# A change to a kernel

A Trainium2 kernel in raw Bass. Each change is traced through the code before it is run; then its result is given, and at the end why.

## The inputs

From the reference program:

~~~python
D_MODEL = 1024
BATCH = 1
SEQ = 512
DEPTH = 2
N_HEADS = 16
HEAD_DIM = 64
A_HEADS = 8
B_HEADS = 8
MOBA_BLOCK = 256
MOBA_TOPK = 3
MOBA_Q_CHUNK = 64
IDX_HEADS = 16
IDX_DIM = 64
DSA_TOPK_MAX = 256
DSA_Q_CHUNK = 128
DILATED_PATTERNS = ((128, 1), (512, 4), (2048, 16))
REL_BUCKETS = 32
REL_MAX_DIST = 128
D_FF = 2816
CONV_WIDTH = 3
RMS_EPS = 1e-6
DEPTH_2 = 1
CTX_LEN = 256
GRID_W = 64
BRANCH_WIDTH = 512
N_BRANCH = 3
A_KV_HEADS = 2
WINDOW = 128
B_KV_HEADS = 2
C_HEADS = 4
C_DK = 128
C_DV = 128
CHUNK = 64
BLOCK = 128
CONV_W = 3
ROPE_THETA = 10000.0
AXIS_ROPE_DIM = HEAD_DIM // 2
N_MOD = 6
EPS = 1e-6
NEG_BIG = -1e30
PROJ_SIZES = (A_HEADS * HEAD_DIM, A_KV_HEADS * HEAD_DIM, A_KV_HEADS * HEAD_DIM,
              B_HEADS * HEAD_DIM, B_KV_HEADS * HEAD_DIM, B_KV_HEADS * HEAD_DIM,
              C_HEADS * C_DK, C_HEADS * C_DK, C_HEADS * C_DK, C_HEADS * C_DV, C_HEADS * C_DV,
              N_BRANCH * D_MODEL)
PROJ_WIDTH = sum(PROJ_SIZES)
def setup_inputs(seed=0):
    out = dict(first_inputs(seed))
    for name, value in second_inputs(seed + 1).items():
        if name != "x":
            out[name + "_2"] = value
    return out
def setup_inputs(seed=0):
    import zlib
    import numpy as np
    out = dict(_drawn_inputs(seed))
    spreads = {}
    factors = {'idx_k_norm': 4.696,
     'attn_norm': 2.96,
     'final_norm': 2.809,
     'ctx_2': 4.4,
     'b_mod_2': 2.826,
     'norm_mix_2': 7.284,
     'norm_ffn_2': 9.971,
     'sink_a_2': 8.0,
     'qn_b_2': 8.0,
     'kn_b_2': 8.0,
     'gn_c_2': 8.0,
     'b_dw_2': 23.633}
    for name, (base, spread) in spreads.items():
        noise = np.random.default_rng([zlib.crc32(name.encode()), seed]).standard_normal(out[name].shape)
        drawn = base * np.exp(spread * noise) if base else spread * noise
        out[name] = jnp.asarray(drawn.astype(out[name].dtype))
    for name, factor in factors.items():
        out[name] = (out[name] * factor).astype(out[name].dtype)
    return out
~~~

## The kernel

This version passes the check below. Parts that the changes do not touch are left out, as marked.

~~~python
import math
from contextlib import ExitStack
import numpy as np
import concourse.bass as bass
from concourse import mybir
F = mybir.dt.float32
R = mybir.dt.float32r
U8 = mybir.dt.uint8
ALU = mybir.AluOpType
ACT = mybir.ActivationFunctionType
AX = mybir.AxisListType
S = 512
D = 1024
KD = 8
# ... lines 15 to 83 left out
    def up(self, step, by=1):
        self.n += by
        self.value[step] = self.n
        return self.sem, by
    def at(self, step):
        return self.sem, 0 if self.counting else self.value[step]
# ... lines 90 to 97 left out
        self.do, self.seen = do, {}
    def wait_ge(self, sem, value):
        if self.seen.get(id(sem), 0) < value:
            self.do.wait_ge(sem, value)
            self.seen[id(sem)] = value
# ... lines 103 to 106 left out
def build_in(nc, t, out, ctx):
# ... lines 108 to 127 left out
    bank = [psum[:, i * 512:i * 512 + 512] for i in range(8)]
# ... lines 129 to 136 left out
    XT = sb("XT", [128, KD, S])
# ... lines 138 to 153 left out
    hf = [sb(f"hf{i}", [128, S]) for i in range(2)]
# ... lines 155 to 167 left out
    mix_at = top[0]
    mixH = sb("mixH", [128, 8, S], R)
    mixL = sb("mixL", [128, 8, S], R)
    qT = sb("qT", [128, 3, S])
    kT = sb("kT", [128, 3, S])
    vR = sb("vR", [128, 3, 4, 128])
    kiT = Sp[:, 1, :]
    wiR = sb("wiR", [128, 4, 16])
    rsT = sb("rsT", [128, 4, 16])
    sco = [None] + [sb(f"sco{i}", [128, 128 * (i + 1)]) for i in range(1, 4)]
    m8 = sb("m8", [128, 8])
    qiS = [sb(f"qi{c}", [128, 2, 384], R, at=mix_at + 3072 * c) for c in range(8)]
    kiH, kiL = [sb(f"ki{x}", [128, S], R, at=mix_at + 24576 + 2048 * (x == "L")) for x in "HL"]
    rl, wit = Pr, Sp[:, 0, :]
    top[0] = mark1
    gH = sb("gH", [128, HALF, S], R)
    gL = sb("gL", [128, HALF, S], R)
    cv = [sb(f"cv{i}", [128, S]) for i in range(2)]
    cg_ = [sb(f"cg{i}", [128, S]) for i in range(2)]
    sg = [sb(f"sg{i}", [128, S]) for i in range(2)]
    cbc1 = sb("cbc1", [128, D])
    ctx_at = top[0]
    mjunk = sb("mjunk", [128, D])
    ctxT = sb("ctxT", [128, KD, CTX], at=ctx_at)
    top[0] = ctx_at + 8192
    cbc = [sb("cbc0", [128, D]), cbc1]
    mbuf = [sb(f"mbuf{i}", [128, D]) for i in range(4)]
    rc = sb("rc", [128, CTX])
    hx = [sb(f"hx{i}", [128, CTX]) for i in range(2)]
    wHx, wLx = [[sb(f"w{x}x{i}", [128, D], R, at=mark1 + (HALF * S * 4, 0)[i == 2] + 6144 + 4096 * (2 * (i % 2) + (x == "L")))
                 for i in range(3)] for x in "HL"]
    ssum_g = hf[1]
    scaled = {"v": hf[0], "g": hf[1]}
    hc_at = mark1 + 2 * HALF * S * 4
    hcH = sb("hcH", [128, KD, CTX], R, at=hc_at)
    hcL = sb("hcL", [128, KD, CTX], R, at=hc_at + 8192)
    top[0] = mark1
    mixed2 = sb("mixed2", [128, 8, S])
    yc_at = top[0]
    yc = sb("yc", [128, 4, S])
    mark3 = top[0]
    zc = [sb(f"zc{i}", [128, 768]) for i in range(2)]
    vc = sb("vc", [128, 768])
    qts = [sb("qt0", [128, S])]
    mark4 = top[0]
    assert mark4 + 9216 <= hc_at
    aqT = sb("aqT", [128, 4, S])
    nothing = sb("nothing", [128, 1])
    top[0] = hc_at + 16384
    SP = sb("SP", [128, 2, 2, 769])
    PU_at = top[0]
    PU = sb("PU", [128, 12, 128])
    bqT = sb("bqT", [128, 4, S])
    akT, bkT = [sb(f"{x}kT", [128, 768], at=yc_at + 2048 + 3072 * i) for i, x in enumerate("ab")]
    avR, bvR = [[sb(f"{x}{i}", [128, 3, 128], at=tails[2 * (x == "bvR") + i]) for i in range(2)]
# ... lines 223 to 228 stand in the diff
    rr = ssum
    hsq = {"kx": sq[0][:], "kc": ssum[:, 0:CTX], "q": sq[0][:]}
    hrs = {"kx": sq[1][:], "kc": ssum[:, CTX:2 * CTX], "q": sq[1][:]}
    top[0] = mark4
    kdT = [sb(f"kdT{d}", [128, 5, 128]) for d in range(2)]
    kd1 = sb("kd1", [128, 640])
    f6 = sb("f6", [128, 2, 4])
    assert top[0] <= hc_at
    top[0] = hc_at + 16384
    t6_0 = sb("t6_0", [128, 768])
    PS = sb("PS", [128, 1536 + 128], at=top[0])
    top[0] += 6144
    t6 = [t6_0, sb("t6_1", [128, 768])]
    kcc = sb("kcc", [128, 1536 + 128], at=top[0])
    top[0] += 6144
    kd = [sb("kd0", [128, 640]), kd1]
    qts.append(sb("qt1", [128, S]))
    hf_pair = sb("hf_pair", [128, 2, S], at=hf_at)
    X = [hf_pair] + [sb(f"X{i}", [128, 2, S]) for i in (1, 2)]
    scT = in_blocks(ssum[:, :])
    sq_pair = sb("sq_pair", [128, 2, S], at=sq_at)
    st8 = [sb(f"st{i}", [128, 3, 128], at=tails[i]) for i in range(3)]
    lmask = sb("lmask", [128, 8, 128], U8, at=tails[5])
    vr = [sb(f"vr{i}", [128, 3, 128], at=tails[6 + i]) for i in range(2)]
    yHs = [sb(f"yH{i}", [128, 4, S], R, at=x) for i, x in enumerate((hc_at, mark3, mark4))]
    yL = sb("yL", [128, 12, S], R, at=mark1)
    acc1 = sb("acc1", [128, S], at=mark3 + 8192)
    assert mark3 + 8192 + 2048 <= mark4
    hcG = sb("hcG", [128, 4, S], at=hc_at + 8192)
    top[0] = hc_at + 16384
    mH = sb("mH", [128, KD, S], R)
    mLs = [sb(f"mL{k}", [128, S], R) for k in range(7)] + [sb("mL7", [128, S], R, at=hc_at + 8192)]
    gt, tmp = sq, hf
    accs = [ssum[:], acc1[:], XT[:, 0, :], XT[:, 1, :], ssum[:], acc1[:], hcG[:, 1, :], hcG[:, 2, :]]
    def yH(c):
        return yHs[c // 4][:, c % 4, :]
    def gate_at(n):
        return XT[:, n, :] if n < 7 else XT[:, 7, :] if n == 11 else hcG[:, n - 7, :]
    def state(d, c):
        n_ = 4 * d + c
        return st8[n_ // 3][:, n_ % 3, :]
    def mask(m):
        return lmask[:, m:m + 1, :].to_broadcast([128, 4, 128])
    def pair_of(x, m, a, step):
        b_ = LEVELS[m]
        both = x[:, a:a + 2 * step].rearrange("p (u m) -> p u m", u=2)[:, :, 0:S]
        return both.rearrange("p u (n r) -> p u n r", r=2 * b_)[:, :, :, 0:b_]
    def lower_upper(x, m):
        return pair_of(x, m, 0, 768 + LEVELS[m])
    def upper_lower(x, m):
        return pair_of(x, m, LEVELS[m], 768 - LEVELS[m])
    def middle(m):
        b_ = LEVELS[m]
        both = PS[:, b_ - 1:b_ - 1 + 2 * 769].rearrange("p (u m) -> p u m", u=2)[:, :, 0:S:2 * b_]
        return both.unsqueeze(3).to_broadcast([128, 2, S // (2 * b_), b_])
# ... lines 284 to 298 left out
    d_x, d_cn, d_sm, d_sm0 = several("d_x", 4), signal("d_cn"), signal("d_sm"), signal("d_sm0")
# ... lines 300 to 304 left out
    d_rope, d_park, d_back = several("d_rope", 2), signal("d_park"), several("d_back", 4)
    w_hi, w_lo, gemm = signal("w_hi"), signal("w_lo"), signal("gemm")
    ev_a, ev_v = signal("ev_a"), signal("ev_v")
    eps_s, x_s, sq_s, ss_v, ss_p, tot = (signal(x) for x in ("eps_s", "x_s", "sq_s", "ss_v", "ss_p", "tot"))
# ... lines 309 to 316 left out
    at_s, at_bz, at_i, at_m, at_x, at_r, at_p, at_t, at_c, at_pv, at_fh, at_low = (
# ... lines 318 to 325 left out
    rp_u, rp_c, rp_d, d_rot = signal("rp_u"), signal("rp_c"), signal("rp_d"), several("d_rot", 2)
# ... lines 327 to 337 left out
    at = {u: n for n, u in enumerate(units)}
# ... lines 339 to 423 left out
    def ac_scale(ac, z, n, to=rs):
# ... lines 425 to 459 left out
    def pe_last_tiles(pe, z, key, ns, high, low, ready):
        for t in range(2):
            for m in (6, 7):
                n = ns[m - 6]
                if t == 0:
                    pe.wait_ge(*low_at(n))
                    pe.wait_ge(*x_s.at((key, m - 3)))
                elif m == 6:
                    pe.wait_ge(*x_s.at((key, 5)))
                else:
                    pe.wait_ge(*x_s.at((key, 6, 0)))
# ... lines 471 to 479 left out
    def ve_half_tile(ve, key, n, m, t, scale):
# ... lines 481 to 483 left out
        ve.do.scalar_tensor_tensor(x_, bank[tile_banks[m, t]][:, tokens(t)], scale, x_, ALU.mult,
                                   ALU.add).then_inc(*x_s.up((key, m) if t else (key, m, 0)))
    def ve_half_norm(ve, k, t):
        if k >= 2:
            ve.wait_ge(*hl_v.at(("ffn2", k - 2, t)))
        ve.do.scalar_tensor_tensor(hf[k % 2][:, tokens(t)], xt(k)[:, tokens(t)], gf[:, k:k + 1], rs[:, tokens(t)], ALU.mult,
                                   ALU.mult).then_inc(*hf_s.up(("ffn2", k, t)))
    def ac_half_high(ac, k, t):
        ac.wait_ge(*hf_s.at(("ffn2", k, t)))
        ac.do.activation(hH[:, k, tokens(t)], hf[k % 2][:, tokens(t)], ACT.Identity,
                         bias=shift_f(k)).then_inc(*hh_s.up(("ffn2", k, t)))
    def ve_half_low(ve, k, t):
        ve.wait_ge(*hh_s.at(("ffn2", k, t)))
        ve.do.scalar_tensor_tensor(hL[:, k, tokens(t)], hf[k % 2][:, tokens(t)], shift_f(k),
# ... lines 498 to 515 left out
    def xt(k):
        return XT[:, k, :]
    def sp_begin(sp):
        def x_tiles(i):
            sp.do.dma_start(XT[:, 2 * i:2 * i + 2, :], t["xT"][:, 2 * i:2 * i + 2, :]).then_inc(*d_x[i].up(0, 16))
# ... lines 521 to 544 left out
    def ac_begin(ac):
# ... lines 546 to 549 left out
        for k in range(KD):
            ac.wait_ge(*d_x[k // 2].at(0))
# ... lines 552 to 558 left out
    def ve_begin(ve):
# ... lines 560 to 564 left out
        for k in range(KD):
            ve.wait_ge(*d_x[k // 2].at(0))
# ... lines 567 to 599 left out
    def evicted(x):
# ... lines 601 to 606 left out
        if x.kind == "wo":
            return x_s.at(((x.name, x.half), x.c))
# ... lines 609 to 640 left out
    def pe_fill(pe, layer):
        def turn(x):
            pe.wait_ge(*ev_a.at(x.n))
            for i in range(4):
                ins = pe.do.transpose(x.bank[:, i * 128:i * 128 + 128], hf[x.c % 2][:, i * 128:i * 128 + 128], ident)
# ... lines 646 to 675 left out
    def ac_fill(ac, layer):
        def turn(x):
            ac.wait_ge(*vt_mm.at((layer, x.c)))
            if x.c >= 3:
                ac.wait_ge(*at_pv.at((attn[layer].key, x.c - 3)))
# ... lines 681 to 685 left out
        for x in fill[layer]:
# ... lines 687 to 701 left out
            elif x.kind == "v":
# ... lines 703 to 707 left out
                ac.do.activation(hf[x.c % 2][:], x.bank, ACT.Copy).then_inc(*ev_a.up(x.n))
            ac_high(ac, x.n + 3)
            if x.kind == "wo" and x.half == 1:
                z = f"ffn{layer}"
                ac.wait_ge(*x_s.at(((x.name, 1), x.c)))
# ... lines 713 to 794 left out
    def ve_index_factors(ve):
# ... lines 796 to 801 left out
        ve.do.scalar_tensor_tensor(hf[0][64:80, :], bank[0][64:80, :], 0.25, rs[64:80, :], ALU.mult,
                                   ALU.mult).then_inc(*ev_v.up((k, "w")))
        ve.wait_ge(*ev_v.at((k, "w")))
        ve.do.tensor_tensor(turned(wit[64:80, :]), in_blocks(hf[0][64:80, :]), in_blocks(rs[64:80, :]),
# ... lines 806 to 851 left out
    def ve_index(ve, n):
# ... lines 853 to 855 left out
        for u in range(2):
            h = 2 * c + u
            w_ = wiR[:, i, h:h + 1]
            if h == 0:
                ve.do.tensor_scalar(sco[i][:], rl[:, n % 2, u, :W], w_, None, ALU.mult).then_inc(*sc_acc.up((n, u)))
            else:
                ve.wait_ge(*sc_acc.at((n, 0) if u else (last_item(n), 1)))
                ve.do.scalar_tensor_tensor(sco[i][:], rl[:, n % 2, u, :W], w_, sco[i][:], ALU.mult,
# ... lines 864 to 887 left out
        if g:
            blocks, runs = [0, 1, 2, 3, 4, 5] if u == 0 else [4, 5, 0, 1, 2, 3], [2, 2, 2]
        else:
            blocks = [b for b in (i - 1, i) if b >= 0] + [4, 5] + [b for b in (i + 1,) if b < 4]
            runs = [len(blocks[:blocks.index(4)]), 2] + [1] * (i < 3)
        return blocks, (1024 if u == 0 else 1920 if g == 0 and i == 0 else 1792), runs
    def wide_issue(s):
        if wide_at(s)[0]:
            return [(u, r) for r in range(3) for u in range(2)]
        runs = [(u, r) for r in range(len(wide_parts(s, 0)[2])) for u in range(2)]
        runs.remove((0, runs[-1][1]))
        return runs + [(0, runs[-1][1])]
    def wide_width(s):
        return 128 * len(wide_parts(s, 0)[0])
    def wide_groups(s):
        every = [(u, k) for u in range(2) for k in range(len(wide_parts(s, u)[0]))]
        return [every[n:n + 4] for n in range(0, len(every), 4)]
    wide_turns = [(s, n) for s in range(wide_n) for n in range(len(wide_groups(s)))]
    def v_rows(g, b):
        return (avR, bvR)[g][b // 3][:, b % 3, :]
    def pe_wide_turn(pe, s, n):
        k = wide_turns.index((s, n))
        if k >= 2:
            pe.wait_ge(*at_c.at(("wide", *wide_turns[k - 2])))
        else:
            pe.wait_ge(*ev_a.at(unit2("q", 0, 0)))
        pe.wait_ge(*at_p.at(("wide", s, 1)))
        for e, (u, x) in enumerate(wide_groups(s)[n]):
            c_ = 1 + 128 * x
            ins = pe.do.transpose(bank[5 + k % 2][:, e * 128:e * 128 + 128], SP[:, s % 2, u, c_:c_ + 128], ident)
        ins.then_inc(*at_t.up(("wide", s, n)))
    def pe_wide(pe):
        for s in range(wide_n + 2):
            if s < wide_n:
                g, c, i = wide_at(s)
                if s:
                    pe.wait_ge(*at_m.at(("wide", s - 1, 1)))
                else:
                    pe.wait_ge(*ev_a.at(unit2("q", 0, 2)))
                pe.wait_ge(*rp_d.at(("q", g, c)))
                pe.wait_ge(*rp_d.at(("k", g)))
                if g:
                    pe.wait_ge(*hn_x.at("kc"))
                else:
                    pe.wait_ge(*ev_a.at((at["win", 4], "ctx")))
                for u, r in wide_issue(s):
                    blocks, at0, runs = wide_parts(s, u)
                    n_, r0 = sum(runs[:r]), 64 * u
                    w_, b, o = 128 * runs[r], blocks[n_], at0 + 128 * n_
                    if u == 0 and o >= 1536:
                        pe.wait_ge(*at_b.at(("wide", s)))
                    ins = pe.do.matmul(psum[:, o:o + w_], (aqT, bqT)[g][r0:r0 + 64, c, i * 128:i * 128 + 128],
                                       (akT, bkT)[g][r0:r0 + 64, b * 128:b * 128 + w_], start=True, stop=True)
                    if (u, r) == (1, 0):
                        ins.then_inc(*at_b.up(("wide", s)))
# ... lines 943 to 950 stand in the diff
                pe.wait_ge(*t6_c.at((g, 0)))
                pe.wait_ge(*t6_c.at((g, 1)))
                pe.wait_ge(*ev_a.at(unit2("q", 1, 0)))
                pe.wait_ge(*at_c.at(("wide", q, len(wide_groups(q)) - 1)))
                parts = [wide_parts(q, u)[0] for u in range(2)]
                nb = len(parts[0])
                for k in range(nb):
# ... lines 958 to 964 stand in the diff
                pe_wide_turn(pe, s - 1, 1)
            yield
            if 1 <= s <= wide_n:
                for n in range(2, len(wide_groups(s - 1))):
                    pe_wide_turn(pe, s - 1, n)
            yield
    def ac_wide_turn(ac, s, n):
# ... lines 972 to 980 stand in the diff
            if s < wide_n:
                g, c, i = wide_at(s)
# ... lines 983 to 992 stand in the diff
                ac_wide_turn(ac, s - 1, 1)
            yield
            if 1 <= s <= wide_n:
                for n in range(2, len(wide_groups(s - 1))):
                    ac_wide_turn(ac, s - 1, n)
            if s == wide_n:
                ac.wait_ge(*at_t.at(("wide", s - 2, 2)))
                ac_forget(ac, 0, 0)
            if s >= 2 and (s - 2) % 4 == 3:
                q = s - 2
                g, c, _ = wide_at(q)
                ac.wait_ge(*at_pv.at(("wide", q)))
                for key in [("q", 1, i) for i in range(4)] if g else [("k", 0), ("k", 1)]:
                    rotated(ac, key)
                    ac.wait_ge(*rp_c.at(key))
                ac.do.activation(mixed2[:, 4 * g + c, :], bank[7], ACT.Copy).then_inc(*at_fh.up(("wide", q // 4)))
            yield
    def ve_wide(ve):
        for s in range(wide_n + 2):
            if s < wide_n:
                g, c, i = wide_at(s)
                W = wide_width(s)
                ve.wait_ge(*at_s.at(("wide", s)))
                ve.wait_ge(*d_band.at(0))
                if s >= 2:
                    ve.wait_ge(*at_t.at(("wide", s - 2, len(wide_groups(s - 2)) - 1)))
                else:
                    ve.wait_ge(*t6_mm.at(1))
                for u in range(2):
                    h = 8 * g + 2 * c + u
                    sink = sc1[:, 40 + c + 4 * u:41 + c + 4 * u]
                    if g == 0:
                        ve.do.tensor_copy(SP[:, s % 2, u, 0:1], sink).then_inc(*at_i.up(("wide", s, u)))
                    bias = nothing[:, 0:1].to_broadcast([128, W]) if g else band[:, 128:640] if i == 0 else band[:, 0:W]
                    o = wide_parts(s, u)[1]
                    ve.do.tensor_tensor_reduce(SP[:, s % 2, u, 1:1 + W], psum[:, o:o + W], bias, 1.0, BIG if g else sink,
                                               ALU.add, ALU.min, mn[:, h:h + 1, i]).then_inc(*at_m.up(("wide", s, u)))
            yield
            if s < wide_n:
                g, c, i = wide_at(s)
                W = wide_width(s)
                h = 8 * g + 2 * c
                ve.wait_ge(*at_x.at(("wide", s, 0)))
                ve.wait_ge(*at_x.at(("wide", s, 1)))
                dcol = den[:, h:h + 2, i]
                ve.do.reciprocal(dcol, dcol).then_inc(*at_r.up(("wide", s)))
                ve.wait_ge(*at_r.at(("wide", s)))
                for u in range(2):
                    p_ = SP[:, s % 2, u, 1:1 + W]
                    ve.do.tensor_scalar(p_, p_, den[:, h + u:h + u + 1, i], None, ALU.mult).then_inc(*at_p.up(("wide", s, u)))
            elif s == wide_n:
                ve.wait_ge(*at_t.at(("wide", s - 2, 2)))
                ve_forget(ve, 0, 0)
            yield
    def beside(steps, more, late=0):
# ... lines 1048 to 1071 left out
    def pe_pairs(pe, a):
        for s in range(35):
# ... lines 1074 to 1093 left out
            if (p := a.end_of(s - 2)) is not None:
# ... lines 1095 to 1103 left out
                ins.then_inc(*at_pv.up((a.key, p)))
# ... lines 1105 to 1118 left out
    def ac_pairs(ac, a):
        for s in range(35):
# ... lines 1121 to 1131 left out
            if (p := a.end_of(s - 2)) is not None:
                ac.wait_ge(*at_pv.at((a.key, p)))
                ac.do.activation(in_blocks(mixH[:, p, :]), turned(bank[7]), ACT.Copy).then_inc(*at_fh.up((a.key, p)))
            if 1 <= s <= 32:
# ... lines 1136 to 1138 left out
                if q % 4 == 0 and q:
                    ac.wait_ge(*at_pv.at((a.key, q // 4 - 1)))
# ... lines 1141 to 1236 left out
    def x_before(key, m):
# ... lines 1238 to 1240 left out
        if key[1]:
            return x_s.at(((key[0], 0), m))
        if key[0] == "wo0":
            return d_x[m // 2].at(0)
        return x_s.at(((("dn0", 1) if key[0] == "wo1" else mix[key[0]]), m))
    def ve_add(ve, key, m, b, n):
        ve.wait_ge(*gemm.at(n))
        ve.wait_ge(*x_before(key, m))
        ve.do.tensor_tensor(xt(m), b, xt(m), ALU.add).then_inc(*x_s.up((key, m)))
# ... lines 1250 to 1294 left out
    def ffn_free(lane, layer):
        if layer == 0:
            lane.wait_ge(*gemm.at(at["wo0", 15]))
            lane.wait_ge(*at_pv.at(("E0", 7)))
            lane.wait_ge(*at_low.at(("E0", 7)))
            lane.wait_ge(*at_bz.at(("E0", 30, 1)))
        elif layer == 1:
            lane.wait_ge(*gemm.at(at["wo1", 15]))
            lane.wait_ge(*at_pv.at(("C1", 7)))
            lane.wait_ge(*at_low.at(("C1", 7)))
        else:
            lane.wait_ge(*gemm.at(at["wout", 7]))
            lane.wait_ge(*m_l.at(7))
            lane.wait_ge(*x_s.at(("wout", 7)))
    def pe_ffn(pe, layer):
        up, down, z = f"up{layer}", f"dn{layer}", normed[layer]
# ... lines 1311 to 1314 left out
        for half in range(2):
            for j in range(HALF):
                n = half * HALF + j
                for what, u, b in (("v", n, j % 2), ("g", 22 + n, 2 + j % 2)):
# ... lines 1319 to 1325 left out
                    elif layer == 2:
                        pe.wait_ge(*x_s.at(("wout", 7)))
                    elif what == "v":
                        pe.wait_ge(*at_m.at((attn[layer].key, 31, 1)))
                    else:
                        pe.wait_ge(*x_s.at(((f"wo{layer}", 1), 7)))
# ... lines 1332 to 1336 left out
            for m in range(8):
                if layer == 2 and half == 1 and m >= 6:
                    continue
                if m >= 3:
                    pe.wait_ge(*x_s.at(((down, half), m - 3)))
                elif half == 1:
                    pe.wait_ge(*x_s.at(((down, 0), (6, 7, 5)[m])))
                else:
                    pe.wait_ge(*(x_s.at(("wout", (6, 7, 5)[m])) if layer == 2 else at_low.at((attn[layer].key, 7))))
# ... lines 1346 to 1365 left out
    def pe_end_sums(pe):
# ... lines 1367 to 1369 left out
        pe.wait_ge(*x_s.at((("dn1", 1), 5)))
        pe.wait_ge(*sgv.at("sum"))
        pe.do.matmul(bank[6], C("ones"), ssum_g[:], start=True, stop=False)
    def pe_last_sums(pe):
        pe.wait_ge(*sgv.at("last"))
        pe.do.matmul(bank[6], C("ones"), hf[0][:], start=False, stop=True).then_inc(*rr_mm.up(0))
# ... lines 1376 to 1398 left out
    def ac_ffn(ac, layer):
        up, down, z = f"up{layer}", f"dn{layer}", normed[layer]
# ... lines 1401 to 1404 left out
        else:
            ac_half_scale(ac, z, 0)
            ac.wait_ge(*x_s.at(("wout", 6)))
            ac_half_square(ac, z, 6, 1)
            for k in range(KD):
                ac_half_high(ac, k, 0)
                if k == 2:
                    ac.wait_ge(*x_s.at(("wout", 7)))
# ... lines 1413 to 1417 left out
        for half in range(2):
# ... lines 1419 to 1456 left out
            for m in range(8):
                if layer == 2 and half == 1 and m >= 6:
                    ac.wait_ge(*x_s.at(((down, 1), m, 0)))
# ... lines 1460 to 1465 left out
                if half == 1:
                    ac.wait_ge(*x_s.at(((down, 1), m)))
                    if layer == 1:
# ... lines 1469 to 1472 left out
                        elif m < 7:
# ... lines 1474 to 1477 left out
                            ac.do.activation(hf[0][:], xt(m), ACT.Square, scale=gain).then_inc(*sg2.up(m))
# ... lines 1479 to 1492 left out
    def ve_ffn(ve, layer, scale=None):
        up, down, z = f"up{layer}", f"dn{layer}", normed[layer]
# ... lines 1495 to 1514 left out
        for half in range(2):
            for j in range(HALF):
                n = half * HALF + j
                q = j % 2
                for what, u, b, dst in (("v", n, q, cv), ("g", 22 + n, 2 + q, cg_)):
# ... lines 1520 to 1529 left out
                    for i, (off, tap) in enumerate(taps):
                        w_ = M(cw, tap * 44 + u, tap * 44 + u + 1)
# ... lines 1532 to 1534 left out
                        ve.do.scalar_tensor_tensor(to, of, w_, to, ALU.mult, ALU.add).then_inc(
# ... lines 1536 to 1538 left out
            for m in range(8):
# ... lines 1540 to 1547 left out
                else:
                    ve.wait_ge(*gemm.at(n))
                    ve.wait_ge(*x_before((down, half), m))
                    ve.do.scalar_tensor_tensor(xt(m), bank[4 + m % 3], scale(m), xt(m), ALU.mult,
                                               ALU.add).then_inc(*x_s.up(((down, half), m)))
                if not (layer == 1 and half == 1 and m == 7):
                    ve_low(ve, n + 3)
                if half == 1 and layer == 1 and 0 < m < 7:
# ... lines 1556 to 1558 left out
                    ve.do.tensor_tensor(ssum_g[:], ssum_g[:], hf[0][:], ALU.add).then_inc(*sgv.up(m))
# ... lines 1560 to 1567 left out
                elif half == 1 and layer == 1 and m == 7:
                    ve.wait_ge(*x_s.at(((down, 1), 7)))
                    ve.wait_ge(*gain_e.at(1))
                    ve.do.scalar_tensor_tensor(hf[0][:], xt(7), sc1[:, 57:58], xt(7), ALU.mult, ALU.mult).then_inc(*sgv.up("last"))
# ... lines 1572 to 1613 left out
        up, down = f"up{layer}", f"dn{layer}"
# ... lines 1615 to 1632 left out
    def ffn0_done(lane):
        lane.wait_ge(*gemm.at(at["dn0", 15]))
        lane.wait_ge(*gl_s.at((0, 1, HALF - 1)))
        lane.wait_ge(*x_s.at((("dn0", 1), 7)))
# ... lines 1637 to 1640 left out
    def ready_x(ve, key):
        return lambda k: ve.wait_ge(*x_s.at((key, k)))
# ... lines 1643 to 1662 left out
    def rope_temp(key):
        return hf[ropes2.index(key) % 2]
# ... lines 1665 to 1670 left out
    def rope_to(key):
        return (akT, bkT)[key[1]][:, 0:S] if key[0] == "k" else (aqT, bqT)[key[1]][:, key[2], :]
# ... lines 1673 to 1713 left out
        ac.do.activation(factor, b, ACT.Ln, scale=1.0 / 64, bias=eps_t[:, 0:1]).then_inc(*hn_ln.up(key))
# ... lines 1715 to 1717 left out
        ac.do.activation(factor, factor, ACT.Exp, scale=-0.5).then_inc(*hn_rs.up(key))
# ... lines 1719 to 1742 left out
    def pe_block2(pe):
        ns = [unit2(*x) for x in front2]
        pe.wait_ge(*up_s.at((1, 21, "g")))
        for i, n in enumerate(ns):
            pe.wait_ge(*low_at(n))
            if i == 2:
                pe.wait_ge(*x_s.at((("dn1", 1), 7)))
# ... lines 1750 to 1782 left out
    def ac_evict2(ac, kind, g, c):
# ... lines 1784 to 1789 left out
        to_ctx = vtmp[g][:, S:768] if kind == "v" else (akT, bkT)[g][:, S:]
# ... lines 1791 to 1798 left out
        ac.do.activation(qtmp[c], bank[b], ACT.Copy, scale=(-0.125, 1.0)[g]).then_inc(*ev_a.up(n))
    def ac_block2(ac):
# ... lines 1801 to 1807 left out
        for k in range(KD):
            ac.wait_ge(*hf_s.at(("mix2", k)))
            ac.do.activation(hH[:, k, :], hf[k % 2][:], ACT.Identity, bias=shift_x(k)).then_inc(*hh_s.up(("mix2", k)))
# ... lines 1811 to 1829 left out
    def ve_block2(ve):
# ... lines 1831 to 1840 left out
        ve.wait_ge(*bl.at("gmf"))
        def part_low(k):
            ve.wait_ge(*hh_s.at(("mix2", k)))
            ve.do.scalar_tensor_tensor(hL[:, k, :], hf[k % 2][:], shift_x(k), hH[:, k, :].bitcast(F), ALU.add,
                                       ALU.subtract).then_inc(*hl_v.up(("mix2", k)))
        for k in range(KD):
            ve.wait_ge(*x_s.at((("dn1", 1), k)))
            if k >= 2:
                ve.wait_ge(*hl_v.at(("mix2", k - 2)))
            ve.do.scalar_tensor_tensor(hf[k % 2][:], xt(k), sc1[:, 48 + k:49 + k], rr[:], ALU.mult,
                                       ALU.mult).then_inc(*hf_s.up(("mix2", k)))
            if k:
                part_low(k - 1)
        part_low(KD - 1)
        for y in front2:
            ve_low(ve, unit2(*y) + 3)
        ve_rope(ve, ("k", 0))
        ve_turn6(ve, 0, [y[:, :, :] for y in avR], 4, 5)
        ve_low(ve, unit2("v", 1, 0) + 3)
        ve_turn6(ve, 1, [y[:, :, :] for y in bvR], 4, 5)
        ve_low(ve, unit2("q", 0, 0) + 3)
        ve_rope(ve, ("q", 0, 0))
        ve_low(ve, unit2("q", 0, 1) + 3)
        ve_head(ve, "kx")
        ve_head(ve, "kc")
        ve_stream(ve, 0, 3)
        ve_rope(ve, ("q", 0, 1))
        ve_rope(ve, ("k", 1))
        ve_low(ve, unit2("q", 0, 2) + 3)
        ve_stream(ve, 3, 6)
        ve_rope(ve, ("q", 0, 2))
        ve_low(ve, unit2("q", 0, 3) + 3)
    def ve_stream(ve, a, b):
        ve.wait_ge(*rs_s.at("end1"))
        for k in range(a, b):
            ve.do.scalar_tensor_tensor(xt(k), xt(k), M("final", k, k + 1), rs[:], ALU.mult,
                                       ALU.mult).then_inc(*x_s.up(("fin1", k)))
    def po_block2(po):
        ffn1_done(po)
        for key in ropes2:
            po_rope(po, key)
    def sp_block2(sp):
        ffn1_done(sp)
        sp.wait_ge(*hl_v.at(("ctx", 7)))
        sp.do.dma_start(ropes[0][:], t["ropes"][:, 0, :]).then_inc(*d_rope[0].up(0, 16))
        sp.do.dma_start(ropes[1][:], t["ropes"][:, 1, :]).then_inc(*d_rope[1].up(0, 16))
        sp.do.dma_start(band[:], t["band"]).then_inc(*d_band.up(0, 16))
        for i, y in enumerate(front2 + units2):
            sp_raw(sp, unit2(*y) + 6)
            if i == 1:
                sp_rope(sp, ("k", 0))
            elif i in (3, 4):
                sp_rope(sp, ("q", 0, i - 3))
            elif i == 5:
                sp_rope(sp, ("k", 1))
# ... lines 1896 to 1907 stand in the diff
            if c == 0:
                pe.wait_ge(*rs_ln.at("end1"))
            else:
                pe.wait_ge(*ev_a.at(unit2("q", 1, c - 1) if c > 1 else unit2("q", 0, 1)))
            for i, _ in enumerate(pe_steps(pe, unit2("q", 1, c), [h_part(pe, "mix2", bank[0 if c else 7])], 2)):
                if c:
                    pe_query_tick(pe, c - 1, i)
                yield
    def pe_query_tick(pe, c, i):
        if i == 1:
            pe.wait_ge(*(hn_ln.at(("q", 1, c - 1)) if c else ev_a.at(unit2("q", 0, 3))))
            pe_head_sum(pe, ("q", 1, c))
    def ac_queries(ac):
        for c in range(4):
            for i in range(4):
                if i == 3:
                    ac_query(ac, 1, c, 0 if c else 7)
                    ac.wait_ge(*ev_a.at(unit2("q", 1, c)))
                    ac.wait_ge(*hn_mm.at(query_before(("q", 1, c))))
                    ac_head_square(ac, ("q", 1, c))
                    ac_high(ac, unit2("q", 1, c) + 3)
                elif c:
                    ac_query_tick(ac, c - 1, i)
                yield
    def ac_query_tick(ac, c, i):
        if i == 1:
            ac.wait_ge(*hn_x.at(query_before(("q", 1, c))))
            ac_head_log(ac, ("q", 1, c))
            ac_head_factor(ac, ("q", 1, c))
    def ve_queries(ve):
        for c in range(4):
            for i in range(4):
                if c == 0 and i == 1:
                    ve_rope(ve, ("q", 0, 3))
                elif c:
                    ve_query_tick(ve, c - 1, i)
                if i == 0 and c:
                    ve_low(ve, unit2("q", 1, c - 1) + 3)
                if i == 0 and c in (1, 2):
                    ve_stream(ve, 5 + c, 6 + c)
                yield
    def ve_query_tick(ve, c, i):
        if i == 2:
            ve_head(ve, ("q", 1, c))
        elif i == 3:
            ve_rope(ve, ("q", 1, c))
    def g_begin(lane):
        lane.wait_ge(*at_pv.at(("wide", wide_n - 1)))
        lane.wait_ge(*at_fh.at(("wide", wide_n // 4 - 1)))
        lane.wait_ge(*at_p.at(("wide", wide_n - 1, 1)))
    def g_order():
        out_ = [("ticks", 0, 2), ("sc", 0, 0), ("fa", 0, 1), ("fb", 0, 0), ("ticks", 0, 2), ("fv", 0, 1), ("sc", 0, 1),
                ("silu", 0), ("ke", 0, 0), ("kd", 0, 0), ("fb", 0, 1), ("ke", 0, 1), ("kd", 0, 1), ("ticks", 0, 4), ("v6", 0),
                ("ticks", 0, 99)]
        for h in range(4):
# ... lines 1963 to 1998 left out
        return bank[1] if gate_of[n] in (0, 2, 4, 5, 6, 7, 9, 11) else bank[0]
    def fill_units(h):
        gates = [(at[gate_unit(n)], "g") for n in range(*EARLY[h])]
        return g_units(0) + gates if h == 0 else gates + g_units(h) if h < 4 else gates
    gate_of = {at[gate_unit(n)]: n for n in range(N_EARLY)}
    def bank_reader(n, b):
        every = [x for h in range(5) for x in fill_units(h)]
        for p, what in reversed(every[:[x[0] for x in every].index(n)]):
            if what in "fbv" and b:
                return ev_a.at((p, "ctx"))
            if (what == "g" and gate_bank(p) is bank[1]) == (b == 1):
                return ev_a.at(p)
        return None
    def g_unit_before(n):
        every = [x for h in range(5) for x in fill_units(h)]
        i = [x[0] for x in every].index(n)
        return every[i - 1] if i else None
    def g_read(n, what):
        return ev_a.at(n if what in "qsg" else (n, "ctx"))
    def pe_heads(pe, h):
        if h == 0:
            yield from pe_queries(pe)
            pe.wait_ge(*ev_a.at(unit2("q", 1, 3)))
        for n, what in fill_units(h):
            if (p := bank_reader(n, 1 if what == "g" and gate_bank(n) is bank[1] else 0)) is not None:
                pe.wait_ge(*p)
            if what == "f" and h == 0:
                pe.wait_ge(*hn_ln.at(("q", 1, 3)))
            if what in "qs":
                for i, _ in enumerate(pe_steps(pe, n, [h_part(pe, "mix2", bank[0])], 2)):
                    if what == "q" and h == 0:
                        pe_query_tick(pe, 3, i)
                    yield
            elif what == "g":
                yield from pe_steps(pe, n, [h_part(pe, "mix2", gate_bank(n))], 1)
            else:
                yield from pe_steps(pe, n, [h_part(pe, "mix2", bank[0]), c_behind(pe, bank_reader(n, 1))], 1)
    def c_behind(pe, before):
        high, low, o, ready = c_part(pe, bank[1][:, :CTX])
        def ready_too(k):
            ready(k)
            if k == 0:
                if before is not None:
                    pe.wait_ge(*before)
        return high, low, o, ready_too
    def ac_heads(ac, h):
        if h == 0:
            yield from ac_queries(ac)
        for n, what in fill_units(h):
            for k in range(3 if what in "qs" else 7):
                if what == "q" and h == 0:
                    ac_query_tick(ac, 3, k)
                if k == 1 and h and n != fill_units(h)[0][0]:
                    ac_high(ac, n + 2)
                yield
# ... lines 2054 to 2060 stand in the diff
                    ac.wait_ge(*g_ty.at(2))
                ac.do.activation(gate_at(gate_of[n]), gate_bank(n), ACT.Copy).then_inc(*ev_a.up(n))
            elif what in "qs":
                if what == "q" and h >= 2:
                    ac.wait_ge(*g_o.at(h - 2))
                elif what == "s" and h == 0:
                    ac.wait_ge(*rp_c.at(("q", 1, 3)))
                ac.do.activation(qts[h % 2][:] if what == "q" else yc[:, h, :], bank[0],
                                 ACT.Silu if h else ACT.Copy).then_inc(*ev_a.up(n))
            else:
                if h and what == "v":
                    ac.wait_ge(*t6_mm.at(("h", h - 1)))
                elif h:
                    ac.wait_ge(*g_fv.at((h - 1, "fb".index(what), 1)))
                dst = {"f": zc[0], "b": zc[1], "v": vc}[what]
                ac.do.activation(dst[:, 0:S], bank[0], ACT.Copy).then_inc(*ev_a.up(n))
                ac.do.activation(dst[:, S:768], bank[1][:, :CTX], ACT.Copy).then_inc(*ev_a.up((n, "ctx")))
            if n != rest_unit(h) and (h == 0 or n == at[gate_unit(N_EARLY - 1)]):
                ac_high(ac, n + 3)
            yield
    def ve_heads(ve, h):
        if h == 0:
            yield from ve_queries(ve)
        for n, what in fill_units(h):
            for k in range(4 if what in "qs" else 8):
                if what == "q" and h == 0:
                    ve_query_tick(ve, 3, k)
                if h and k == 2 and n != fill_units(h)[0][0]:
                    ve_low(ve, n + 2)
                if h == 0 and k == 0:
                    ve_low(ve, (unit2("q", 1, 3) if what == "q" else g_unit_before(n)[0]) + 3)
                if k == (3 if what in "qs" else 7) and n == at[gate_unit(N_EARLY - 1)]:
                    ve_low(ve, n + 3)
                yield
    def ticks(gens, make, lane, h, n):
        if h not in gens:
            gens[h] = make(lane, h)
        for _ in range(n):
            next(gens[h], None)
    def z_done(lane, h, d):
        lane.wait_ge(*ev_a.at((at["win", (16, 20)[d] + h], "ctx")))
    def tail_bank(h):
        return bank[3]
    def pe_tail(pe, h):
        pe.wait_ge(*hn_s.at(("t", h)))
        pe.wait_ge(*g_cp.at((h, 7)))
        pe.do.matmul(tail_bank(h), C("ones"), sq[0][:], start=True, stop=True).then_inc(*hn_mm.up(("t", h)))
    def ac_tail_square(ac, h):
        ac.wait_ge(*g_o.at(h))
# ... lines 2110 to 2116 stand in the diff
        ac.wait_ge(*hn_mm.at(("t", h)))
        if h:
            ac.wait_ge(*g_tz.at(h - 1))
        ac.do.activation(rs[:], tail_bank(h), ACT.Ln, scale=1.0 / 128, bias=eps_t[:, 0:1]).then_inc(*hn_ln.up(("t", h)))
        ac.wait_ge(*hn_ln.at(("t", h)))
        ac.do.activation(rs[:], rs[:], ACT.Exp, scale=-0.5).then_inc(*hn_rs.up(("t", h)))
    def ve_tail(ve, h):
        ve.wait_ge(*hn_rs.at(("t", h)))
        if h < 3:
            ve.do.tensor_tensor(rs[:], XT[:, 7, :], rs[:], ALU.mult).then_inc(*g_ty.up(h))
        else:
            ve.do.scalar_tensor_tensor(rs[:], bank[2], M("gn"), rs[:], ALU.mult, ALU.mult).then_inc(*g_ty.up(h))
    def po_tail(po, h):
        po.wait_ge(*g_ty.at(h))
        po.wait_ge(*silu_at(h, "s"))
        po.do.tensor_tensor(yc[:, h, :], yc[:, h, :], rs[:], ALU.mult).then_inc(*g_tz.up(h))
    def ac_split(ac, c):
        ac.do.activation(yH(c), branch(c), ACT.Copy).then_inc(*y_h.up(c))
    def ve_split(ve, c):
        ve.wait_ge(*y_h.at(c))
        ve.do.tensor_tensor(yL[:, c, :], branch(c), yH(c).bitcast(F), ALU.subtract).then_inc(*y_lv.up(c))
    def branch(c):
        return mixed2[:, c, :] if c < 8 else yc[:, c - 8, :]
    def ac_sigmoid(ac, n):
        ac.wait_ge(*ev_a.at(at[gate_unit(n)]))
        ac.do.activation(gate_at(n), gate_at(n), ACT.Sigmoid).then_inc(*m_g.up(MERGE[n]))
    def ac_forget(ac, h, d):
        z_done(ac, h, d)
        ac.do.activation(t6[d][:], zc[d][:], ACT.Abs).then_inc(*g_fa.up((h, d, 0)))
        ac.wait_ge(*g_fa.at((h, d, 0)))
        ac.do.activation(t6[d][:], t6[d][:], ACT.Exp, scale=-1.0).then_inc(*g_fa.up((h, d, 1)))
        ac.wait_ge(*g_fa.at((h, d, 1)))
        ac.do.activation(t6[d][:], t6[d][:], ACT.Ln, bias=1.0).then_inc(*g_fa.up((h, d, 2)))
    def ve_forget(ve, h, d):
        ve.wait_ge(*g_fa.at((h, d, 2)))
        z_done(ve, h, d)
        if h:
            ve.wait_ge(*g_dk.at((h - 1, 7)))
            ve.wait_ge(*g_ke.at((h - 1, d)))
            ve.wait_ge(*g_qe.at(h - 1))
            ve.wait_ge(*g_fe.at((h - 1, d, 1)))
        lf = prefix(d, 0, 768)
        ve.do.scalar_tensor_tensor(lf, zc[d][:], 0.0, t6[d][:], ALU.min, ALU.subtract).then_inc(*g_fv.up((h, d, 0)))
        ve.wait_ge(*g_fv.at((h, d, 0)))
        ve.do.tensor_tensor(t6[d][:], lf, zc[d][:], ALU.subtract).then_inc(*g_fv.up((h, d, 1)))
    def ve_scan(ve, h, d):
        ve.wait_ge(*g_fv.at((h, d, 1)))
        def along(a, b, keep, before, tell):
            x = prefix(d, a, b)
            x = x[:, ::-1] if d else x
            ve.do.tensor_tensor_scan(x, keep, x, before, ALU.mult, ALU.add).then_inc(*g_sc.up((h, d, tell)))
        along(*((0, 256), (256, 512))[d], C("fresh"), 0.0, 0)
        along(*((256, 512), (0, 256))[d], C("fresh"), 0.0, 1)
        along(*((512, 640), (640, 768))[d], C("ones"), 0.0, 2)
        ve.wait_ge(*g_sc.at((h, d, 2)))
# ... lines 2172 to 2420 left out
    def pe_merge(pe):
# ... lines 2422 to 2443 left out
        for m in range(2, 6):
            if m >= 3:
                pe.wait_ge(*x_s.at(("wout", m - 3)))
# ... lines 2447 to 2454 left out
    def ac_merge(ac):
# ... lines 2456 to 2477 left out
        for m in range(6):
            ac_high(ac, at["wout", m] + 3)
            ac.wait_ge(*x_s.at(("wout", m)))
# ... lines 2481 to 2483 left out
        for m in (6, 7):
            ac_high(ac, at["wout", m] + 3)
            ac.wait_ge(*x_s.at(("wout", m, 0)))
            ac_half_square(ac, "ffn2", m, 0)
        ac_high(ac, at["up2", 23])
    def ve_merge(ve):
# ... lines 2490 to 2515 left out
        for m in range(6):
# ... lines 2517 to 2519 left out
            ve.do.scalar_tensor_tensor(xt(m), bank[4 + m % 3], modT[:, 16 + m, 0:1], xt(m), ALU.mult,
                                       ALU.add).then_inc(*x_s.up(("wout", m)))
# ... lines 2522 to 2548 left out
    def sp_merge(sp):
        for n, (m, br) in enumerate(MERGE):
# ... lines 2551 to 2553 left out
            if n in (10, 12, 14):
# ... lines 2555 to 2557 left out
                sp.do.dma_start(XT[:, 2 * i:2 * i + 2, :], t["park"][:, 2 * i:2 * i + 2, :]).then_inc(*d_back[i].up(0, 16))
            elif n == 18:
                sp.wait_ge(*m_l.at(3))
                sp.do.dma_start(XT[:, 0:2, :], t["park"][:, 0:2, :]).then_inc(*d_back[0].up(0, 16))
# ... lines 2562 to 2579 left out
    def scalar_program(ac):
# ... lines 2581 to 2594 left out
        for m in (6, 7):
            ac.wait_ge(*x_s.at((("dn2", 1), m)))
# ... lines 2597 to 2602 left out
    def vector_program(ve):
# ... lines 2604 to 2616 left out
        for t in range(2):
# ... lines 2618 to 2626 left out
            for a, b in last_stores if t else ():
                ve.wait_ge(*fin_g.at(b - 1))
                x_ = XT[:, a:b, tokens(t)]
# ... lines 2630 to 2645 left out
    def sync_program(sp):
# ... lines 2647 to 2657 left out
        for k in range(0, KD, 2):
            sp.wait_ge(*fin_s.at((k + 1, 0)))
            sp.do.dma_start(out[:, k:k + 2, tokens(0)], XT[:, k:k + 2, tokens(0)]).then_inc(*d_out.up((k, 0), 16))
        for a, b in last_stores:
            sp.wait_ge(*fin_s.at((b - 1, 1)))
            sp.do.dma_start(out[:, a:b, tokens(1)], XT[:, a:b, tokens(1)]).then_inc(*d_out.up((b - 1, 1), 16))
# ... lines 2664 to 2782 left out
def kernel(**inputs):
# ... lines 2784 to 2789 left out
    t["park"] = nc.dram_tensor("park", (128, KD, S), F, kind="Internal").ap()
# ... lines 2791 to 2796 left out
~~~

## The check

Each version is built for the chip and then run in the instruction-level simulator with its race detector on. The run must end, and the outputs must be finite and agree with the reference within bounds. A version can fail by a data race, a semaphore race, a deadlock, NaN or inf, wrong values, a read of memory that it has not written, or a refusal by the build. The simulator fills memory that was never written with NaN and refuses most reads of bytes that still belong to an earlier tile. The race detector takes semaphore waits and drains, with what follows from them, as order. Queue order serves between TensorE's matmuls and transposes, except in the row-tile case below; on another engine it does not order a compute instruction's write after an earlier compute instruction's read, whatever the distance. It also counts as data races, when nothing orders them, two engines on one PSUM bank and 32-partition quadrant, reads included; two matmuls from different row tiles of one tiling mode into one bank and quadrant; and two Pool instructions in which different Q7 cores both read or both write the same 16 partitions, the cores being counted from each operand's start partition. A wait on an engine's compute instruction covers its earlier compute instructions. Most reads of SBUF or PSUM bytes last written under another tensor's name are refused, padding included.

## Change 1, to the kernel above

~~~diff
--- before.py
+++ after.py
@@ -223,6 +223,7 @@
                 for x in ("avR", "bvR")]
     band = sb("band", [128, 640])
     ropes = [sb("rope0", [128, S], at=yc_at), sb("rope1", [128, S])]
+    PUs = [[PU[:, 4 * n:4 * n + 4, :] for n in range(3)], [x.rearrange("p (b n) -> p b n", n=128) for x in (XT[:, 3, :], XT[:, 4, :], XT[:, 5, :])]]
     vtmp = [SP[:, 0, g, 0:768] for g in range(2)]
     ktmp = [mixed2[:, g, :] for g in range(2)]
     qtmp = [mixed2[:, 4 + i, :] for i in range(4)]
@@ -943,8 +944,7 @@
                 ins.then_inc(*at_s.up(("wide", s)))
             if s == wide_n:
                 yield
-            if s >= 2:
-                q = s - 2
+            for q in (s - 3, s - 2) if s % 2 and s > 1 else ():
                 g, c, i = wide_at(q)
                 if i == 0 and q:
                     pe.wait_ge(*at_fh.at(("wide", q // 4 - 1)))
@@ -958,7 +958,7 @@
                     for u in range(2):
                         c0 = 64 * u
                         ins = pe.do.matmul(bank[7][c0:c0 + 64, 128 * i:128 * i + 128], v_rows(g, parts[u][k])[:, c0:c0 + 64],
-                                           PU[:, u * nb + k, :], start=k == 0, stop=k == nb - 1)
+                                           PUs[q % 2][(u * nb + k) // 4][:, (u * nb + k) % 4, :], start=k == 0, stop=k == nb - 1)
                 ins.then_inc(*at_pv.up(("wide", q)))
             if 1 <= s <= wide_n:
                 pe_wide_turn(pe, s - 1, 0)
@@ -972,9 +972,11 @@
         k = wide_turns.index((s, n))
         w_ = len(wide_groups(s)[n])
         ac.wait_ge(*at_t.at(("wide", s, n)))
-        if s:
-            ac.wait_ge(*at_pv.at(("wide", s - 1)))
-        ac.do.activation(PU[:, 4 * n:4 * n + w_, :], bank[5 + k % 2][:, :128 * w_].rearrange("p (e n) -> p e n", n=128),
+        if s > 1:
+            ac.wait_ge(*at_pv.at(("wide", s - 2)))
+        elif s:
+            ac.wait_ge(*d_x[1].at("park"))
+        ac.do.activation(PUs[s % 2][n][:, 0:w_, :], bank[5 + k % 2][:, :128 * w_].rearrange("p (e n) -> p e n", n=128),
                          ACT.Copy).then_inc(*at_c.up(("wide", s, n)))
     def ac_wide(ac):
         for s in range(wide_n + 2):
@@ -983,10 +985,12 @@
                 lo, hi = g, 1 + wide_width(s)
                 for u in range(2):
                     h = 8 * g + 2 * c + u
+                    if s and s % 2 == 0:
+                        ac_wide_turn(ac, s - 1, u)
                     ac.wait_ge(*at_m.at(("wide", s, u)))
                     ac.do.activation(SP[:, s % 2, u, lo:hi], SP[:, s % 2, u, lo:hi], ACT.Exp, scale=-1.0,
                                      bias=mn[:, h:h + 1, i], accum_out=den[:, h:h + 1, i]).then_inc(*at_x.up(("wide", s, u)))
-                    if s:
+                    if s % 2:
                         ac_wide_turn(ac, s - 1, u)
             elif s == wide_n:
                 ac_wide_turn(ac, s - 1, 0)
@@ -1896,12 +1900,15 @@
                 sp_rope(sp, ("q", 0, 2))
             elif i == 6:
                 sp_rope(sp, ("q", 0, 3))
+        sp.wait_ge(*x_s.at(("fin1", 5)))
+        sp.do.dma_start(t["park"][:, 3:6, :], XT[:, 3:6, :]).then_inc(*d_x[1].up("park", 16))
         for c in range(4):
             sp_raw(sp, unit2("q", 1, c) + 6)
             if c < 3:
                 sp_rope(sp, ("q", 1, c))
         sp.wait_ge(*x_s.at(("fin1", 7)))
-        sp.do.dma_start(t["park"], XT[:]).then_inc(*d_park.up(0, 16))
+        sp.do.dma_start(t["park"][:, 0:3, :], XT[:, 0:3, :]).then_inc(*d_park.up(0, 16))
+        sp.do.dma_start(t["park"][:, 6:8, :], XT[:, 6:8, :]).then_inc(*d_park.up(1, 16))
         sp_rope(sp, ("q", 1, 3))
     def pe_queries(pe):
         for c in range(4):
@@ -2054,7 +2061,7 @@
             ac.wait_ge(*gemm.at(n))
             if what == "g":
                 if gate_of[n] < 7:
-                    ac.wait_ge(*d_park.at(0))
+                    ac.wait_ge(*d_park.at(1))
                 elif gate_of[n] < 11:
                     ac.wait_ge(*gemm.at(at["win", 27]))
                 else:
@@ -2110,7 +2117,7 @@
         ac.do.activation(sq[0][:], bank[2], ACT.Square).then_inc(*hn_s.up(("t", h)))
     def ve_output(ve, h):
         ve.wait_ge(*g_o.at(h))
-        ve.wait_ge(*d_park.at(0))
+        ve.wait_ge(*d_park.at(1))
         ve.wait_ge(*hn_s.at(("t", h)))
         ve.do.tensor_scalar(XT[:, 7, :], bank[2], M("gn"), None, ALU.mult).then_inc(*g_oc.up(h))
     def ac_tail(ac, h):
~~~

### Trace

1. Hunks in order.
 - `PUs`: parity 0 is `PU` cut into three groups of four blocks; parity 1 is `XT` rows 3, 4, 5, each viewed as [128,4,128].
 - `pe_wide`: PV now runs for `q in (s - 3, s - 2)` at odd `s > 1`.
 - PV moving operand becomes `PUs[q % 2][...]`; bank 7 unchanged.
 - `ac_wide_turn`: waits `at_pv` of `s - 2`, or `d_x[1].at("park")` for s = 1; writes `PUs[s % 2][n]`.
 - `ac_wide`: for even s the turns of s-1 go before the Exp, for odd s after it.
 - `sp_block2`: an early park of rows 3:6 on `d_x[1]`; the late park is split into rows 0:3 and 6:8 on `d_park`.
 - Gate eviction and `ve_output` wait `d_park.at(1)`.

2. Views. One `XT` row has 512 fp32, so `p (b n) -> p b n` with n=128 gives four blocks, the same as `PU[:, 4n:4n+4, :]`. Both are fp32 SBUF, and `XT` keeps its own name for write and read, so no foreign-name read arises. The operand [128,128] at `(u*nb+k)//4`, `%4` is a plain 2-D slice. For g=1, nb=6, the flat index runs 0..11, groups 0..2. For g=0, i=0, nb=4 it runs 0..7, groups 0 and 1. For i=1, nb=5, 0..9; group 2 has w_=2 and reads stop at 9. Every block read was written by a turn, since `wide_groups` enumerates (u,k) in the same flat order.

3. Does PV cover every q? With `units` of 2 groups, 4 chunks and 4 blocks, wide_n is 32 (the `(s-2) % 4 == 3` evictions and `wide_n // 4` fit), and the loop runs s=0..33. s=3 gives q=0,1; s=5 gives 2,3; s=17 gives 14,15; s=33 gives 30,31. All 32 appear once and in order, so `at_pv` values stay increasing.

4. Buffer reuse: can the ACT copy overwrite blocks that PV still reads? Turn t writes parity t%2 and waits `at_pv.at(("wide", s - 2))`, the previous user of that parity. Turn 2 waits pv(0), turn 3 waits pv(1), turn 31 waits pv(29). Turn 0 writes `PU` for the first time, as before; turn 1 writes `XT` rows. A wait on a PE instruction covers the PV matmuls before it. Reuse is ordered.

5. Is there a cycle between PE and ACT? Odd s: at s=3 PE issues scores(3), then pv(0) and pv(1), then transposes of 2. pv(1) waits `at_c(1, last)`, written by ACT in its step 2. That copy waits `d_x[1]` park and `at_t(1, ·)`, which PE issued in step 2. ACT's step-3 turn 2 waits pv(0), issued in PE step 3 before the transposes of 2. Even s: at s=4 ACT does turn(3,0) before Exp(4,0). It needs `at_t(3,0)` from PE step 4, which follows scores(4) and `at_p(3,1)`; VE scaled unit 3 in its step 3, after Exp(3). Turn 3 waits pv(1), issued by PE in step 3. PE's scores(4) wait `at_m(3,1)`, not an Exp of 4. At s=5, pv(2) and pv(3) wait turns of 2 and 3, copied in ACT steps 3 and 4; the third group, of unit 2, is copied in the second half of step 3, waiting pv(0). The last: s=33, pv(31) waits turn 31 copied in ACT step 32. There is no cycle.

6. Transpose banks 5 and 6: PE turn k waits `at_c` of k-2. At even s, (s-1,1) waits the last or earlier group of s-2, or so; those copies precede in ACT order. Third groups remain in the second half on both sides. That chain is intact.

7. Bank 7. ACT evicts at s=5, 9, ..., 33 with q=3, 7, ..., 31 after `at_pv(q)`; pv(3) is issued at PE step 5. pv(4) is at PE step 7, waiting `at_fh(0)`. For the last, s=33 evicts q=31 after pv(31) of that step. Query 0 also uses bank 7, and pv still waits `ev_a.at(unit2("q", 1, 0))`. Delaying pv(0) by one step only gives that more room.

8. Are rows 3..5 free when turn 1 writes? Their last writer is `ve_stream(ve, 3, 6)`, with `x_s` ("fin1", 5). SP waits that and then reads rows 3:6 by DMA, `d_x[1].up("park", 16)`. The wait value is 32: 16 from the initial load plus 16. The Trainium skill says only the full increment means all the data has moved, and 32 is full for both. The two DMAs on `d_x[1]` are never in flight together, because fin1 follows consumption of the load. Earlier VE reads of xt (mix2) precede fin1 on VE; ACT's squares of xt feed the sums behind the `rs` that `ve_stream` uses. So reads before the write are covered through fin1 and the DMA.

9. Does the new SP wait stall what produces fin1 5? VE reaches `ve_stream(ve, 3, 6)` after `ve_rope(ve, ("k", 1))` and `ve_low(unit2("q", 0, 2) + 3)`. SP issued the rope of ("k",1) at i == 5 and weights up to six ahead of the last unit of `units2` before this wait. The held-back `sp_raw(q10 + 6)` is beyond what VE needs there. `sp_raw` itself is left out, but the indices leave three units of slack. It closes without a cycle.

10. Who else writes rows 3..5 during wide? `gate_at(n)` for n<7 writes them in `ac_heads`. `fill_units(0)` puts gates after `g_units(0)`. `g_order` starts with two ticks before ("fa", 0, 1), which needs the `b` unit, and `v6` follows further ticks, so the gates that write rows 3 to 5 likely come after `g_begin`, whose `at_pv.at(("wide", wide_n - 1))` covers every PE read of `XT`. How `beside` spends ticks is left out; the printed order points past wide. Rows 6 and 7 are finished by `ve_stream` at queries, and touch other rows.

11. Split park on `d_park`: 16 then 32, both possibly in flight together. The skill warns that a wait on the first multiple may pass early with a shared semaphore. Both printed waiters were moved to `at(1)` = 32, which needs every increment. A waiter in left-out lines cannot be judged. Coverage of DRAM is 0:3, 3:6, 6:8, all eight rows. `sp_merge` read-backs follow gate work on ACT, which waited 32 on `d_park` and, earlier, 32 on `d_x[1]`, so both parks precede them.

12. PU region later: `t6_0` lies over the first 3072 bytes of `SP`, and the first prefix ends near byte 6148, below `PU` at 12352. The early `ac_forget` and `ve_forget` at s=32 therefore do not meet pv(30), now delayed to step 33. Later writers stand behind `g_begin`.

13. Weighing: no fault followed to a failure. The riskiest new access is the ACT write into `XT` rows 3..5 at turn 1, closed by `ac.wait_ge(*d_x[1].at("park"))`. What remains open is a left-out wait on `d_park` or tick timing in `beside`. The forecast is a pass.

Verdict before the run: it passes the check (chance of passing: 82 in 100).

### Result

The version passed the check. It also gave the right result on a Trainium2 chip.

## Why change 1 passed

A near version failed with a data race:

~~~text
RaceCondition: Single-core race (core 0)
WRITE(hf0_68) without proper synchronization with prior op READ(hf0_68) which is Pool instruction #166, but this WRITE is only synchronized with Pool instructions through #162.
Prior Instruction I-21559 :  PL TensorTensor wait:S[rp_c]>=7 out=[dt.float32@bqT_142_set:[[2048, 128], [1, 512]]] in=[dt.float32@bqT_142_set:[[2048, 128], [1, 512]], dt.float32@hf0_68_set:[[512, 128], [1, 512]]] op=AluOpType.add  update:S[rp_d]++1
Current Instruction I-19678 : ACT Activation wait:S[at_t]>=67 out=[dt.float32@hf0_68_set:[[512, 128], [1, 512]]] in=[dt.float32@psum_set+2560:[[4096, 128], [1, 512]], 0, 1, 0] func=ActivationFunctionType.Copy  update:S[at_c]++1
~~~

From that version to this one (the hunks that bear on the fault; 3 others are left out):

~~~diff
--- before.py
+++ after.py
@@ -224,5 +224,5 @@
     band = sb("band", [128, 640])
     ropes = [sb("rope0", [128, S], at=yc_at), sb("rope1", [128, S])]
-    PUs = [[PU[:, 4 * n:4 * n + 4, :] for n in range(3)], [x.rearrange("p (b n) -> p b n", n=128) for x in (hf[0][:], hf[1][:], akT[:, 0:512])]]
+    PUs = [[PU[:, 4 * n:4 * n + 4, :] for n in range(3)], [x.rearrange("p (b n) -> p b n", n=128) for x in (XT[:, 3, :], XT[:, 4, :], XT[:, 5, :])]]
     vtmp = [SP[:, 0, g, 0:768] for g in range(2)]
     ktmp = [mixed2[:, g, :] for g in range(2)]
@@ -975,4 +975,6 @@
         if s > 1:
             ac.wait_ge(*at_pv.at(("wide", s - 2)))
+        elif s:
+            ac.wait_ge(*d_x[1].at("park"))
         ac.do.activation(PUs[s % 2][n][:, 0:w_, :], bank[5 + k % 2][:, :128 * w_].rearrange("p (e n) -> p e n", n=128),
                          ACT.Copy).then_inc(*at_c.up(("wide", s, n)))
@@ -1897,4 +1901,6 @@
             elif i == 6:
                 sp_rope(sp, ("q", 0, 3))
+        sp.wait_ge(*x_s.at(("fin1", 5)))
+        sp.do.dma_start(t["park"][:, 3:6, :], XT[:, 3:6, :]).then_inc(*d_x[1].up("park", 16))
         for c in range(4):
             sp_raw(sp, unit2("q", 1, c) + 6)
@@ -1902,5 +1908,6 @@
                 sp_rope(sp, ("q", 1, c))
         sp.wait_ge(*x_s.at(("fin1", 7)))
-        sp.do.dma_start(t["park"], XT[:]).then_inc(*d_park.up(0, 16))
+        sp.do.dma_start(t["park"][:, 0:3, :], XT[:, 0:3, :]).then_inc(*d_park.up(0, 16))
+        sp.do.dma_start(t["park"][:, 6:8, :], XT[:, 6:8, :]).then_inc(*d_park.up(1, 16))
         sp_rope(sp, ("q", 1, 3))
     def pe_queries(pe):
~~~

The easiest place to break is the first write into the odd `PUs` group, at s = 1, because no earlier PV protects it: `at_pv.at(("wide", s - 2))` only starts at s = 2. Here that write goes to `XT` rows 3 to 5. SP waits `x_s.at(("fin1", 5))`, sends `t["park"][:, 3:6, :]`, and ACT waits `d_x[1].at("park")`, value 32 on the printed increments, before its copy. Later copies wait for the PV two units back, while PV is issued in pairs at odd s.

The near version put the odd group in `hf[0][:], hf[1][:], akT[:, 0:512]` with no wait at s = 1 but the one on `at_t`, which covers PE's transposes. `rope_temp` uses `hf`, so Pool was still reading it: I-21559 reads `hf0_68` and writes `bqT_142`, and is Pool instruction #166, while ACT's I-19678 was ordered only through #162. I-19678 copies 512 columns from bank 5 (offset 2560), which fits unit 1, group 0; that it is this turn is likely, as the message does not give it. The deciding rule, from the check and the message, is that another engine's read must be covered by a wait before the write. Moving the group to `XT` removes Pool's rope reads; the early park and its wait order the rest.

The trace in hindsight. The forecast was right. Step 8 decided it: `ve_stream`, the early park and the wait of 32 order the first write into rows 3 to 5, with step 4 covering later reuse and step 5 the changed turn order. Step 6 is vague ("the last or earlier group of s-2, or so"): `(s-1, 1)` waits for exactly the last group of s-2, which holds. Step 8 on ACT's squares, step 9 on `sp_raw`, step 10 on `beside` and step 12 on `prefix` rest on left-out lines. The simulator run settles the open doubts in step 13 about unseen `d_park` waits and tick timing for the check; the chip's right result is one further run.

To carry over. When a second buffer is placed in memory borrowed from another stage, check the first write into it: the reuse wait does not yet apply, so see that waits or drains, with what follows from them, order it after every engine and DMA that still reads or writes those bytes.
